# A change to a kernel

A Trainium2 kernel in raw Bass. Each change is traced through the code before it is run; then its result is given, and at the end why.

## The inputs

From the reference program:

~~~python
D_MODEL = 1024
BATCH = 1
SEQ = 1024
DEPTH = 1
CHUNK = 64
QBLK = 128
N_MEM = 256
HEAD_DIM = 64
FOX_HEADS = 8
FOX_W = FOX_HEADS * HEAD_DIM
SWA_HEADS = 8
SWA_KV_HEADS = 2
SWA_Q_W = SWA_HEADS * HEAD_DIM
SWA_KV_W = SWA_KV_HEADS * HEAD_DIM
WINDOW = 128
WINDOW_CHUNKS = WINDOW // CHUNK
MEM_HEADS = 4
MEM_HEAD_DIM = 128
MEM_W = MEM_HEADS * MEM_HEAD_DIM
N_BRANCH = 3
ROPE_THETA = 10000.0
D_FF = ((8 * D_MODEL + 3 * 256 - 1) // (3 * 256)) * 256
EPS = 1e-6
IN_SPLITS = (FOX_W, FOX_W, FOX_W, FOX_HEADS, SWA_Q_W, SWA_KV_W, SWA_KV_W, MEM_W, N_BRANCH * D_MODEL)
D_IN = sum(IN_SPLITS)
kernel_name = 'hybrid_fox_swa_memxattn_gated_block'
_drawn_inputs = setup_inputs
def setup_inputs(seed: int = 0) -> dict:
    key = jax.random.key(seed)
    ks = jax.random.split(key, 20)
    f32 = jnp.float32
    def nrm(k, shape, fan_in):
        return jax.random.normal(k, shape, f32) * (fan_in ** -0.5)
    def gain(k, dim):
        return 1.0 + 0.05 * jax.random.normal(k, (DEPTH, dim), f32)
    return {
        'x': jax.random.normal(ks[0], (BATCH, SEQ, D_MODEL), f32),
        'mem': jax.random.normal(ks[1], (BATCH, N_MEM, D_MODEL), f32),
        'g_mix_pre': gain(ks[2], D_MODEL),
        'g_mix_post': gain(ks[3], D_MODEL),
        'w_in': nrm(ks[4], (DEPTH, D_MODEL, D_IN), D_MODEL),
        'b_fgate': 3.0 + 0.5 * jax.random.normal(ks[5], (DEPTH, FOX_HEADS), f32),
        'b_branch': 0.02 * jax.random.normal(ks[6], (DEPTH, N_BRANCH * D_MODEL), f32),
        'sinks': 0.5 * jax.random.normal(ks[7], (DEPTH, SWA_HEADS), f32),
        'g_mem': gain(ks[8], D_MODEL),
        'w_mem_kv': nrm(ks[9], (DEPTH, D_MODEL, 2 * MEM_W), D_MODEL),
        'w_o_fox': nrm(ks[10], (DEPTH, FOX_W, D_MODEL), FOX_W),
        'w_o_swa': nrm(ks[11], (DEPTH, SWA_Q_W, D_MODEL), SWA_Q_W),
        'w_o_mem': nrm(ks[12], (DEPTH, MEM_W, D_MODEL), MEM_W),
        'w_out': nrm(ks[13], (DEPTH, D_MODEL, D_MODEL), D_MODEL),
        'g_ffn_pre': gain(ks[14], D_MODEL),
        'g_ffn_post': gain(ks[15], D_MODEL),
        'w_ffn_in': nrm(ks[16], (DEPTH, D_MODEL, 2 * D_FF), D_MODEL),
        'w_ffn_out': nrm(ks[17], (DEPTH, D_FF, D_MODEL), D_FF),
    }
def setup_inputs(seed=0):
    import zlib
    import numpy as np
    out = dict(_drawn_inputs(seed))
    spreads = {}
    factors = {'b_branch': 8.0, 'sinks': 64.0, 'g_mem': 2.951}
    for name, (base, spread) in spreads.items():
        noise = np.random.default_rng([zlib.crc32(name.encode()), seed]).standard_normal(out[name].shape)
        drawn = base * np.exp(spread * noise) if base else spread * noise
        out[name] = __import__('jax').numpy.asarray(drawn.astype(out[name].dtype))
    for name, factor in factors.items():
        out[name] = (out[name] * factor).astype(out[name].dtype)
    return out
~~~

## The kernel

This version passes the check below. Parts that the changes do not touch are left out, as marked.

~~~python
from contextlib import ExitStack
import numpy as np
import concourse.bass as bass
from concourse import mybir
F32, F32R, BF16 = mybir.dt.float32, mybir.dt.float32r, mybir.dt.bfloat16
ALU, ACT, AX = mybir.AluOpType, mybir.ActivationFunctionType, mybir.AxisListType
P = 128
D = 1024
S = 1024
KD = D // P
NT = S // P
HALF = 512
# ... lines 13 to 19 left out
FOX, SWA, MEM = 0, 1, 2
# ... lines 21 to 24 left out
    def sb(self, name, shape, dtype=F32, side=None):
        return self.stack.enter_context(self.nc.sbuf_tensor(name, shape, dtype, side=side))
    def ps(self, name, shape, dtype=F32):
        return self.stack.enter_context(self.nc.psum_tensor(name, shape, dtype))
    def sem(self, name):
        made = self.nc.alloc_semaphore(name)
        Kit.sems.append(made)
        return made
# ... lines 33 to 37 left out
def f32(ap):
    return ap.bitcast(F32)
# ... lines 40 to 52 left out
class Projection:
    def __init__(self, kit, T, name, nb, turns, col, before=None):
        self.T, self.nb, self.turns, self.col, self.before = T, nb, turns, col, before
# ... lines 56 to 73 left out
    def split_high(self, act, turn, b):
# ... lines 75 to 79 left out
        act.activation(W.view(W.hi, b), W.view(W.raw, b), ACT.Copy).then_inc(W.hi_ready, 1)
    def split_low(self, dve, turn, b):
        W = self.W
        dve.wait_ge(W.hi_ready, turn * self.nb + b + 1)
        dve.tensor_tensor(W.view(W.lo, b), W.view(W.raw, b), f32(W.view(W.hi, b)),
                          ALU.subtract).then_inc(W.lo_ready, 1)
    def project(self, pe, turn, first, last):
        W, T = self.W, self.T
        if isinstance(turn, int) and turn == 0 and first == 0 < last and self.before:
            had = self.before
            if had.before:
                pe.wait_ge(had.kept, had.turns * 2 * had.nb + 2)
        for n in range(first, last):
            b, half, k = n // (2 * KD), (n // KD) % 2, n % KD
            if n % (2 * KD) == 0:
                pe.wait_ge(W.lo_ready, turn * self.nb + b + 1)
            if k == 0:
                pe.wait_ge(self.kept, turn * (2 * self.nb) + 2 * b + half + 1)
# ... lines 98 to 102 left out
    def keep(self, act, turn, n):
        act.wait_ge(self.done, turn * (2 * self.nb) + n + 1)
        act.activation(self.T.raw[:, n // 2, HALF * (n % 2):HALF * (n % 2 + 1)], self.T.proj_ps[:, n % 2, :],
                       ACT.Copy).then_inc(self.kept, 1)
    def swap_halves(self, sp, turn, b):
        raw, rot = self.T.raw, self.T.rot
        sp.wait_ge(self.kept, (turn * self.nb + b) * 2 + 2 + 2)
        for q in range(4):
            sp.dma_start(rot[32 * q:32 * q + 32, b, :], raw[32 * (q ^ 1):32 * (q ^ 1) + 32, b, :])\
                .then_inc(self.rot_loaded[b], 16)
    def rope(self, pool, turn, b):
        raw, rot = self.T.raw[:, b, :], self.T.rot[:, b, :]
        pool.wait_ge(self.rot_loaded[b], 64 * (turn + 1))
        pool.tensor_tensor(raw, raw, self.T.rope[:, 0, :], ALU.mult).then_inc(self.roped, 1)
        pool.tensor_tensor(rot, rot, self.T.rope[:, 1, :], ALU.mult).then_inc(self.roped, 1)
        pool.wait_ge(self.roped, (turn * self.nb + b) * 3 + 2)
        pool.tensor_tensor(raw, raw, rot, ALU.add).then_inc(self.roped, 1)
def normalise_stage(nc, T):
    with ExitStack() as stack:
        kit = Kit(nc, stack)
# ... lines 123 to 129 stand in the diff
        turned_ps = kit.ps("turned_ps", [P, 4, HALF])
        kv_ps = kit.ps("kv_ps", [P, 2, HALF])
        loaded = [kit.sem(f"nat_loaded{i}") for i in range(4)]
# ... lines 133 to 139 left out
        W = Weights(kit, "wkv", 3, D, T.w_raw, T.w_hi, T.w_lo)
# ... lines 141 to 148 left out
        def _(sp):
# ... lines 150 to 154 left out
            for t, (src, *_) in enumerate(tiles):
# ... lines 156 to 158 left out
                if t == 0:
                    sp.dma_start(gains[:, 0, :], T.d["g_mem"][0:1, :].to_broadcast([P, D])).then_inc(g_loaded, 16)
                    sp.dma_start(T.ident[:], T.d["ident"]).then_inc(consts_loaded, 16)
                if t == 1:
                    sp.dma_start(gains[:, 1, :], T.d["g_mix_pre"][0:1, :].to_broadcast([P, D])).then_inc(g_loaded, 16)
# ... lines 164 to 167 left out
        def _(act):
# ... lines 169 to 174 left out
            def split_w(n):
# ... lines 176 to 178 left out
                act.activation(W.view(W.hi, n % 3), W.view(W.raw, n % 3), ACT.Copy).then_inc(W.hi_ready, 1)
            def keep_kv(n):
                act.wait_ge(kv_done, n + 1)
                act.activation(T.mem_kv[:, n, :], kv_ps[:, n % 2, 0:N_MEM], ACT.Copy).then_inc(kv_kept, 1)
            square(0)
            square(1)
            for t, (_, _, hi, _, at) in enumerate(tiles):
# ... lines 186 to 189 left out
                for b in range(2):
                    act.wait_ge(turned, 2 * t + b + 1)
                    act.activation(hi[:, 4 * b:4 * b + 4, P * at:P * (at + 1)],
                                   turned_ps[:, (2 * t + b) % 4, :].rearrange("p (c n) -> p c n", c=4),
                                   ACT.Copy).then_inc(hi_done, 1)
# ... lines 195 to 207 left out
        def _(dve):
# ... lines 209 to 217 left out
            for t, (_, _, hi, lo, at) in enumerate(tiles):
                if t < n_kv:
                    dve.wait_ge(W.hi_ready, t + 1)
                    dve.tensor_tensor(W.view(W.lo, t % 3), W.view(W.raw, t % 3), f32(W.view(W.hi, t % 3)),
                                      ALU.subtract).then_inc(W.lo_ready, 1)
                if t + 1 < n_tiles:
                    scale(t + 1)
                for b in range(2):
                    dve.wait_ge(hi_done, 2 * t + b + 1)
                    cut = (slice(None), slice(4 * b, 4 * b + 4), slice(P * at, P * (at + 1)))
                    dve.tensor_tensor(lo[cut],
                                      turned_ps[:, (2 * t + b) % 4, :].rearrange("p (c n) -> p c n", c=4),
                                      f32(hi[cut]), ALU.subtract).then_inc(lo_done, 1)
# ... lines 231 to 262 left out
def shared_stage(nc, T):
    with ExitStack() as stack:
        kit = Kit(nc, stack)
        blocks = [COL["flog"], COL["sk"], COL["sv"]]
        nb = len(blocks)
        mine = Projection(kit, T, "sh", nb, 1, lambda turn, b: blocks[b])
        W, done = mine.W, mine.done
        mq = T.projection[MEM] = Projection(kit, T, "mem", 2, 2, lambda turn, b: COL["mq"] + (2 * turn + b) * P, mine)
        ps = kit.ps("shared_ps", [P, 2, 2, HALF])
        turn_ps = kit.ps("shared_turn_ps", [P, 2, HALF])
        nh = 8
        z, az, ez, sp_, lf, ones, cum, cum8 = (kit.sb(n, [nh, S]) for n in (
# ... lines 275 to 281 stand in the diff
        kept = kit.sem("shared_kept")
        rot_loaded, roped = kit.sem("shared_rot_loaded"), kit.sem("shared_roped")
        mem_hi_done, mem_done = kit.sem("mem_hi_done"), kit.sem("mem_split_done")
# ... lines 285 to 288 left out
        def _(sp):
            for n in range(nb):
# ... lines 291 to 297 left out
            for q in range(4):
                sp.dma_start(rot[32 * q:32 * q + 32, :], raw[32 * (q ^ 1):32 * (q ^ 1) + 32, 0, :])\
# ... lines 300 to 306 left out
        def _(act):
# ... lines 308 to 310 left out
            act.activation(T.mk_hi[:], T.mem_kv[:, 0:4, :], ACT.Copy).then_inc(mem_hi_done, 1)
            for b in range(2):
                act.wait_ge(turned, b + 1)
                act.activation(T.mv_hi[:, 2 * b:2 * b + 2, :, :],
                               turn_ps[:, b, :].rearrange("p (h t d) -> p h t d", h=2, t=2),
                               ACT.Copy).then_inc(mem_hi_done, 1)
# ... lines 317 to 326 left out
            for n in range(2):
                for h in range(2):
                    act.wait_ge(done, 2 * (n + 1) + h + 1)
                    act.activation(raw[:, n, HALF * h:HALF * (h + 1)], ps[:, 1 - n, h, :],
                                   ACT.Copy).then_inc(kept, 1)
# ... lines 332 to 334 left out
            for kv in range(2):
                for half in range(2):
                    act.activation(T.k1[64 * half:64 * half + 64, kv, :], raw[64 * kv:64 * kv + 64, 0, :],
                                   ACT.Copy).then_inc(k_hi, 1)
            for b in range(2):
                act.wait_ge(turned, 2 + b + 1)
                act.activation(T.v[:, :, 4 * b:4 * b + 4, 0, :],
                               turn_ps[:, b, :].rearrange("p (t h d) -> p h t d", t=4, h=2),
                               ACT.Copy).then_inc(v_hi, 1)
# ... lines 344 to 346 left out
        def _(dve):
# ... lines 348 to 351 left out
            dve.tensor_tensor(T.mk_lo[:], T.mem_kv[:, 0:4, :], f32(T.mk_hi[:]), ALU.subtract).then_inc(mem_done, 1)
            for b in range(2):
                dve.wait_ge(mem_hi_done, b + 2)
                dve.tensor_tensor(T.mv_lo[:, 2 * b:2 * b + 2, :, :],
                                  turn_ps[:, b, :].rearrange("p (h t d) -> p h t d", h=2, t=2),
                                  f32(T.mv_hi[:, 2 * b:2 * b + 2, :, :]), ALU.subtract).then_inc(mem_done, 1)
            dve.wait_ge(small_loaded, 48)
            dve.tensor_scalar(T.sink_raw[:], T.sink[:], 1.0 / T.scale[SWA], None, ALU.mult).then_inc(mem_done, 1)
            dve.wait_ge(gate_act, 4)
            dve.scalar_tensor_tensor(out=lf[:], in0=z[:], scalar=0.0, in1=sp_[:],
                                     op0=ALU.min, op1=ALU.subtract).then_inc(gate_dve, 1)
# ... lines 363 to 365 left out
            dve.tensor_scalar(cum8[:], cum[:], -1.0 / T.scale[FOX], None, ALU.mult).then_inc(gate_dve, 2)
# ... lines 367 to 370 left out
            dve.tensor_tensor(rot[:], rot[:], T.rope[:, 1, :], ALU.mult).then_inc(roped, 1)
            dve.wait_ge(roped, 2)
            dve.tensor_tensor(raw[:, 0, :], raw[:, 0, :], rot[:], ALU.add).then_inc(roped, 1)
            for kv in range(2):
                dve.wait_ge(k_hi, 2 * kv + 2)
                rows = slice(64 * kv, 64 * kv + 64)
                for half in range(2):
                    dve.tensor_tensor(T.k2[64 * half:64 * half + 64, kv, :], raw[rows, 0, :],
                                      f32(T.k1[rows, kv, :]), ALU.subtract).then_inc(k_done, 1)
            for b in range(2):
                dve.wait_ge(v_hi, b + 1)
                dve.tensor_tensor(T.v[:, :, 4 * b:4 * b + 4, 1, :],
                                  turn_ps[:, b, :].rearrange("p (t h d) -> p h t d", t=4, h=2),
                                  f32(T.v[:, :, 4 * b:4 * b + 4, 0, :]), ALU.subtract).then_inc(v_done, 1)
        @block.tensor
        def _(pe):
# ... lines 387 to 393 left out
            for n in range(nb):
# ... lines 395 to 407 left out
            for b in range(2):
                for t in range(4):
                    at = P * (4 * b + t)
# ... lines 411 to 417 stand in the diff
    turns = {FOX: 4, SWA: 2, MEM: 2}[branch]
    nb = {FOX: 3, SWA: 2, MEM: 2}[branch]
    heads = {FOX: 2, SWA: 4, MEM: 2}[branch]
    chunks = {FOX: 1, SWA: 2, MEM: 2}[branch]
    units = [(a, g) for a in range(heads) for g in range(NT // 2)]
    NU = len(units)
    NQ = 2 * NU
    def keys(i):
        return {FOX: (0, i + 1), SWA: (max(i - 1, 0), i + 1), MEM: (0, 2)}[branch]
# ... lines 427 to 449 left out
    maxima_of = [len(x) if branch == FOX or w[0] != w[1] else 1 for x, w in zip(pieces, widths)]
    first_bank = [sum(banks_of[:n]) for n in range(NU + 1)]
    first_max = [sum(maxima_of[:n]) for n in range(NU + 1)]
    NB, NM = first_bank[NU], first_max[NU]
    RS = 3
    STEPS = NU + 4
    PROBS = 3
    bank = lambda it, n: (n if branch == FOX else it * NB + n) % RS
    unit_of_chunk = NU // chunks
    places, start_groups = 2 * (NU + 2), START[branch]
    def plan(n_blocks):
        left = n_blocks * 2 * KD - start_groups
        fill_at = [start_groups + (left * p) // places for p in range(places + 1)]
        split_before = {b: max(0, next(t for t in range(STEPS) if fill_at[2 * t + 2] > 2 * KD * b) - 2)
                        for b in range(n_blocks)}
        return fill_at, split_before
# ... lines 466 to 473 stand in the diff
        kept, raw, roped = own.kept, T.raw, own.roped
        coming = None
        if branch == MEM:
            coming = T.projection[SWA] = Projection(kit, T, "swa", 2, 2,
                                                    lambda turn, b: COL["sq"] + (2 * turn + b) * P, own)
        if branch == SWA:
            coming = T.projection[FOX] = Projection(
                kit, T, "fox", 3, 4, lambda turn, b: turn * P + (COL["fq"], COL["fk"], COL["fv"])[b], own)
        prob = kit.sb(name + "_prob", [P, PROBS, 2, S if branch == FOX else 2 * P])
# ... lines 483 to 489 stand in the diff
        top = kit.sb(name + "_top", [P, 2, 2, 2])
        top2 = kit.sb(name + "_top2", [P, 2, 2])
        if branch == MEM:
            q_hi, q_lo = (kit.sb("mem_" + n, [P, heads, S], F32R) for n in ("q_hi", "q_lo"))
            k_hi, k_lo, v_hi, v_lo = T.mk_hi, T.mk_lo, T.mv_hi, T.mv_lo
        else:
            q_both = kit.sb(name + "_q", [P, heads, S], F32R)
        if branch == SWA:
            k1, k2, v = T.k1, T.k2, T.v
        if branch == FOX:
            k1 = kit.sb("fox_k1", [P, 2, S], F32R)
            k2 = kit.sb("fox_k2", [P, S], F32R)
            v = kit.sb("fox_v", [P, 2, NT, 2, HD], F32R)
            cum_b = kit.sb("fox_cum", [P, 2, S])
        score_ps = kit.ps(name + "_score_ps", [P, RS, HALF])
        turn_ps = kit.ps(name + "_turn_ps", [P, 2, HALF])
# ... lines 506 to 511 stand in the diff
        topped = kit.sem(name + "_topped")
        negated = kit.sem(name + "_negated")
        exped = kit.sem(name + "_exped")
# ... lines 515 to 520 left out
        pt_lo_done = kit.sem(name + "_pt_lo_done")
        pv_done = kit.sem(name + "_pv_done")
        lower_kept = kit.sem(name + "_lower_kept")
        out_done = kit.sem(name + "_out_done")
# ... lines 525 to 534 stand in the diff
            if turns > 2:
                with engine.Fori(0, turns - 1) as it:
                    body(it, own, it + 1)
            else:
                for it in range(turns - 1):
                    body(it, own, it + 1)
            body(turns - 1, coming, 0)
        @block.sync
        def _(sp):
            for c in range(chunks):
                sp.sem_inc(stored[c], 1)
            def load_cum(turn, a, wait):
                sp.wait_ge(maxed, wait)
                sp.dma_start(cum_b[:, a, :], T.cum_dram[bass.ds(turn * 2 + a, 1), :].to_broadcast([P, S]))\
                    .then_inc(cum_loaded[a], 16)
            def body(it, nxt, turn, later, later_turn):
                if branch == FOX:
                    load_cum(it, 1, it * NM + RS)
                if branch == SWA:
                    own.swap_halves(sp, it, 1)
                for b in range(later.nb if later else 0):
                    later.load(sp, later_turn, b)
                    if b == 1 and nxt.rot_loaded:
                        nxt.swap_halves(sp, turn, 0)
                if branch == FOX and nxt:
                    load_cum(turn, 0, it * NM + first_max[NU // 2] + RS)
                for c in range(chunks):
                    sp.wait_ge(out_done, it * NU + (c + 1) * unit_of_chunk + 1)
                    sp.dma_start(out_dram[bass.ds(P * (it * chunks + c), P), :], out_sb[:, c, :])\
                        .then_inc(stored[c], 16)
            if branch == FOX:
                load_cum(0, 0, RS)
            if turns > 2:
                with sp.Fori(0, turns - 2) as it:
# ... lines 569 to 576 stand in the diff
                act.sem_inc(coming.kept, 2)
            act.sem_inc(exped, 2 * RS)
            def unpack(it, c):
                if c == 1:
                    act.wait_ge(scored, it * NB + 1)
                rows, swapped = slice(64 * c, 64 * c + 64), slice(64 - 64 * c, P - 64 * c)
                if branch == FOX:
                    act.wait_ge(kept, it * 2 * nb + 4 + 2)
                    act.activation(q_both[rows, c, :], raw[rows, 0, :], ACT.Copy).then_inc(act_unpacked, 1)
                    act.activation(k1[swapped, c, :], raw[rows, 1, :], ACT.Copy).then_inc(act_unpacked, 1)
                if branch == SWA:
                    act.wait_ge(roped, (it * nb + c + 1) * 3)
                    for h in range(2):
                        act.activation(q_both[64 * h:64 * h + 64, 2 * c + h, :], raw[64 * h:64 * h + 64, c, :],
                                       ACT.Copy).then_inc(act_unpacked, 1)
                if branch == MEM:
                    act.wait_ge(kept, (it * nb + c) * 2 + 2 + 2)
                    act.activation(q_hi[:, c, :], raw[:, c, :], ACT.Copy).then_inc(act_unpacked, 1)
            def unpack_values(it):
                act.wait_ge(pv_done, it * NU + 1)
                for b in range(2):
# ... lines 598 to 604 stand in the diff
                    i = 2 * units[u][1] + q
                    nk = P * (keys(i)[1] - keys(i)[0])
                    p = prob[:, u % PROBS, q, 0:nk]
                    n, c = bank(it, first_bank[u]), 2 * P * q
                    act.activation(p, p if branch == FOX else score_ps[:, n, c:c + nk], ACT.Exp,
                                   bias=neg[:, u % 2, q:q + 1], scale=scale,
                                   accum_out=den[:, u % 2, q:q + 1]).then_inc(exped, 1)
                if branch == SWA:
                    head = heads * it + units[u][0]
                    act.activation(esink[:, u % 2, :], neg[:, u % 2, :], ACT.Exp,
                                   bias=T.sink[:, head:head + 1]).then_inc(sunk, 1)
            def split_hi(it, u):
                for s, pack in enumerate(packs[u]):
                    n, w = first_pack[u] + s, width_of(pack)
                    act.wait_ge(turned, it * NS + n + 1)
                    act.activation(pt_hi[:, u % 2, s, 0:w], turn_ps[:, n % 2, 0:w], ACT.Copy).then_inc(pt_hi_done, 1)
            def keep_lower(it, u):
                if branch != MEM:
                    act.wait_ge(pv_done, it * NU + u + 2)
                    act.activation(tmp[:, u % 2, :], out_ps[64:P, 0:2 * P], ACT.Copy).then_inc(lower_kept, 1)
            def body(it, nxt, turn):
                fill_at, split_before = plan(nxt.nb) if nxt else (None, None)
                kept_halves = 0
# ... lines 628 to 654 stand in the diff
        def _(dve):
            dve.sem_inc(maxed, RS)
            dve.sem_inc(pt_lo_done, 2)
            dve.sem_inc(out_done, 1)
            def low(out, whole, high):
                dve.tensor_tensor(out, whole, f32(high), ALU.subtract).then_inc(dve_unpacked, 1)
            def unpack(it, c):
                rows, swapped = slice(64 * c, 64 * c + 64), slice(64 - 64 * c, P - 64 * c)
                if c == 1:
                    dve.wait_ge(scored, it * NB + 1)
                if branch == FOX:
                    n = it * DVE_U + DVE_EARLY * c
                    dve.wait_ge(kept, it * 2 * nb + 4 + 2)
                    dve.tensor_copy(k1[rows, c, :], raw[rows, 1, :]).then_inc(dve_unpacked, 1)
                    dve.wait_ge(act_unpacked, it * ACT_U + 2 * c + 1)
                    low(q_both[swapped, c, :], raw[rows, 0, :], q_both[rows, c, :])
                    dve.wait_ge(dve_unpacked, n + 1)
                    low(k2[rows, :], raw[rows, 1, :], k1[rows, c, :])
                if branch == SWA:
                    for h in range(2):
                        mine, other = slice(64 * h, 64 * h + 64), slice(64 - 64 * h, P - 64 * h)
                        dve.wait_ge(act_unpacked, it * ACT_U + 2 * c + h + 1)
                        low(q_both[other, 2 * c + h, :], raw[mine, c, :], q_both[mine, 2 * c + h, :])
                if branch == MEM:
                    dve.wait_ge(act_unpacked, it * ACT_U + c + 1)
# ... lines 680 to 689 stand in the diff
                if branch == FOX:
                    if g == 0:
                        dve.wait_ge(cum_loaded[a], 16 * it + 16)
# ... lines 693 to 720 left out
            def normalise(it, u):
                dve.wait_ge(exped, it * NQ + 2 * u + 2 + 2 * RS)
                total = den
                if branch == SWA:
                    dve.wait_ge(sunk, it * NU + u + 1)
                    dve.tensor_tensor(den2[:, u % 2, :], den[:, u % 2, :], esink[:, u % 2, :],
                                      ALU.add).then_inc(summed, 1)
                    dve.wait_ge(summed, it * NU + u + 1)
                    total = den2
                dve.reciprocal(inv[:, u % 2, :], total[:, u % 2, :]).then_inc(inverted, 1)
                dve.wait_ge(inverted, it * NU + u + 1)
# ... lines 732 to 736 left out
            def split_lo(it, u):
                for s, pack in enumerate(packs[u]):
                    n, w = first_pack[u] + s, width_of(pack)
                    dve.wait_ge(pt_hi_done, it * NS + n + 1)
                    dve.tensor_tensor(pt_lo[:, u % 2, s, 0:w], turn_ps[:, n % 2, 0:w], f32(pt_hi[:, u % 2, s, 0:w]),
                                      ALU.subtract).then_inc(pt_lo_done, 1)
            def keep_out(it, u):
                a, g = units[u]
                at = slice(2 * P * g, 2 * P * (g + 1))
# ... lines 746 to 751 stand in the diff
                else:
                    dve.wait_ge(lower_kept, it * NU + u + 1)
                    rows = slice(64 * (a % 2), 64 * (a % 2) + 64)
                    dve.tensor_tensor(out_sb[rows, chunk, at], out_ps[0:64, 0:2 * P], tmp[:, u % 2, :],
                                      ALU.add).then_inc(out_done, 1)
            def body(it, nxt, turn):
                split_before = plan(nxt.nb)[1] if nxt else None
# ... lines 759 to 781 stand in the diff
            if branch == SWA:
                own.rope(pool, 0, 1)
                own.rope(pool, 1, 0)
                own.rope(pool, 1, 1)
            if branch == MEM:
                coming.rope(pool, 0, 0)
        @block.tensor
        def _(pe):
            pe.sem_inc(scored, 1)
            pe.sem_inc(pv_done, 1)
            def turn_values(it):
                pe.wait_ge(kept, (it + 1) * 2 * nb + 2)
                pe.wait_ge(pt_lo_done, it * NS + 2)
                for b in range(2):
                    for t in range(4):
                        mm = pe.transpose(turn_ps[:, b, P * t:P * (t + 1)],
                                          raw[:, 2, P * (4 * b + t):P * (4 * b + t + 1)], T.ident[:])
                    mm.then_inc(v_turned, 1)
            def scores(it, u):
                a, g = units[u]
                if u == 0:
# ... lines 803 to 810 stand in the diff
                    k0 = keys(2 * g + q)[0]
                    cut = slice(P * (2 * g + q), P * (2 * g + q + 1))
                    at = slice(P * k0 + c, P * k0 + c + w)
                    n = first_bank[u] + b
                    if branch == FOX:
# ... lines 816 to 819 left out
                    if branch == MEM:
# ... lines 821 to 823 left out
                    else:
                        rows = slice(64 * (a % 2), 64 * (a % 2) + 64)
                        kk1, kk2 = (k1[:, a, at], k2[rows, at]) if branch == FOX else \
# ... lines 827 to 834 left out
                    if branch == FOX or q == 1:
                        mm.then_inc(scored, 1)
            def transposes(it, u):
                g = units[u][1]
                pe.wait_ge(normed, it * NQ + 2 * u + 2)
                for s, pack in enumerate(packs[u]):
                    n = first_pack[u] + s
                    pe.wait_ge(pt_lo_done, it * NS + n + 1)
                    for j, a, b, to in pack:
                        for q in range(a // P, b // P):
                            at = P * (j - keys(2 * g + q)[0])
                            c = to + P * q - a
                            mm = pe.transpose(turn_ps[:, n % 2, c:c + P], prob[:, u % PROBS, q, at:at + P],
                                              T.ident[:])
                    mm.then_inc(turned, 1)
# ... lines 850 to 856 stand in the diff
                for s, j, a, b, to in parts:
                    first, last = (s, j, a, b, to) == parts[0], (s, j, a, b, to) == parts[-1]
                    out, hi, lo = out_ps[:, a:b], pt_hi[:, u % 2, s, to:to + b - a], pt_lo[:, u % 2, s, to:to + b - a]
                    if branch == MEM:
                        mm = product(pe, out, v_hi[:, heads * it + head, j, :], v_lo[:, heads * it + head, j, :],
                                     hi, lo, start=first, stop=last)
                    else:
                        vv = v[:, head if branch == FOX else it, j, :, :].rearrange("p a d -> p (a d)")
# ... lines 865 to 867 left out
            def body(it, nxt, turn):
                fill_at = plan(nxt.nb)[0] if nxt else None
                scores(it, 0)
                if branch == FOX:
                    turn_values(it)
                if nxt:
                    nxt.project(pe, turn, 0, start_groups)
                for t in range(STEPS - 1):
                    if 2 <= t < NU + 2:
                        transposes(it, t - 2)
                    if nxt and t < NU + 2:
                        nxt.project(pe, turn, fill_at[2 * t], fill_at[2 * t + 1])
                    if t >= 3:
                        outputs(it, t - 3)
                    if nxt and t < NU + 2:
                        nxt.project(pe, turn, fill_at[2 * t + 1], fill_at[2 * t + 2])
# ... lines 884 to 889 stand in the diff
        NJ = KD
        KO = 4
        width = (KD + KO) * P
        W = Weights(kit, "wmg", 2, width, T.w_raw, T.w_hi, T.w_lo)
        o_hi, o_lo = (kit.sb(n, [P, 2, KO, S], F32R) for n in ("branch_hi", "branch_lo"))
        o_raw = kit.sb("branch_raw", [P, S])
# ... lines 896 to 912 left out
        def _(sp):
            def load(b, j, s, n):
                if n is not None:
                    sp.wait_ge(W.lo_ready, n - 1)
                sp.dma_start(W.view(W.raw, s, 0, KD * P).rearrange("p (k n) -> p k n", k=KD),
                             w_in[:, :, bass.ds(j * P + (COL["glog"] + b * D), P)]).then_inc(W.loaded[s], 16)
# ... lines 919 to 940 left out
        def _(act):
            def split_w(s, n):
                act.wait_ge(W.loaded[s], n * 16 + (32 - 16 * s))
                act.activation(W.view(W.hi, s), W.view(W.raw, s), ACT.Copy).then_inc(W.hi_ready, 1)
# ... lines 945 to 955 left out
            def split_branch(b, it):
                act.wait_ge(raw_loaded, it * 16 + ((b - 1) * KO * 16 + 16))
                act.sem_inc(waited, 1)
                act.activation(o_hi[:, b % 2, bass.ds(it, 1), :].rearrange("p a s -> p (a s)"), o_raw[:],
                               ACT.Copy).then_inc(o_hi_done, 1)
# ... lines 961 to 967 left out
            for c in range(KO):
                act.activation(o_hi[:, 0, c, :], T.merged[:, c, :], ACT.Copy).then_inc(o_hi_done, 1)
# ... lines 970 to 975 left out
        def _(dve):
            dve.sem_inc(weighted, 2)
            def split_w(s, n):
                dve.wait_ge(W.hi_ready, n + 1)
                dve.tensor_tensor(W.view(W.lo, s), W.view(W.raw, s), f32(W.view(W.hi, s)),
                                  ALU.subtract).then_inc(W.lo_ready, 1)
# ... lines 982 to 996 left out
            def split_branch(b, it):
                dve.wait_ge(o_hi_done, it + (b * KO + 1))
                cut = bass.ds(it, 1)
                dve.tensor_tensor(o_lo[:, b % 2, cut, :].rearrange("p a s -> p (a s)"), o_raw[:],
                                  f32(o_hi[:, b % 2, cut, :]).rearrange("p a s -> p (a s)"),
                                  ALU.subtract).then_inc(o_lo_done, 1)
# ... lines 1003 to 1008 left out
            for c in range(KO):
                dve.wait_ge(o_hi_done, c + 1)
                dve.tensor_tensor(o_lo[:, 0, c, :], T.merged[:, c, :], f32(o_hi[:, 0, c, :]),
                                  ALU.subtract).then_inc(o_lo_done, 1)
# ... lines 1013 to 1042 left out
def output_stage(nc, T):
    with ExitStack() as stack:
        kit = Kit(nc, stack)
# ... lines 1046 to 1050 left out
        turn_ps = kit.ps("out_turn_ps", [P, 2, HALF])
        gains = kit.sb("out_gains", [P, 2, D])
# ... lines 1053 to 1091 left out
        def _(sp):
            for n, (_, j) in enumerate(slots):
# ... lines 1094 to 1097 left out
                if n == 2:
                    for i, name in enumerate(("g_mix_post", "g_ffn_pre")):
                        sp.dma_start(gains[:, i, :], T.d[name][0:1, :].to_broadcast([P, D])).then_inc(g_loaded, 16)
# ... lines 1101 to 1104 left out
        def _(act):
            def split_w(n):
# ... lines 1107 to 1109 left out
                act.activation(W.view(W.hi, n % 3), W.view(W.raw, n % 3), ACT.Copy).then_inc(W.hi_ready, 1)
# ... lines 1111 to 1124 left out
            def split_h(t):
                for b in range(2):
                    act.wait_ge(turned, 2 * t + b + 1)
                    act.activation(T.h2_hi[:, 4 * b:4 * b + 4, P * t:P * (t + 1)],
                                   turn_ps[:, b, :].rearrange("p (c n) -> p c n", c=4),
                                   ACT.Copy).then_inc(h_hi_done, 1)
            for j in range(KD):
                act.activation(m_hi[:, j, :], T.merged[:, j, :], ACT.Copy).then_inc(m_hi_done, 1)
# ... lines 1133 to 1159 left out
        def _(dve):
            def split_w(n):
                dve.wait_ge(W.hi_ready, n + 1)
                dve.tensor_tensor(W.view(W.lo, n % 3), W.view(W.raw, n % 3), f32(W.view(W.hi, n % 3)),
                                  ALU.subtract).then_inc(W.lo_ready, 1)
# ... lines 1165 to 1179 left out
            def renormalise(t):
                dve.wait_ge(rooted_x1, t + 1)
                dve.scalar_tensor_tensor(out=normed[:, t % 2, :], in0=x1[:, t, :], scalar=stat[:, t, 4:5],
                                         in1=gains[:, 1, :], op0=ALU.mult, op1=ALU.mult).then_inc(renormed, 1)
            def split_h(t):
                for b in range(2):
                    dve.wait_ge(h_hi_done, 2 * t + b + 1)
                    cut = (slice(None), slice(4 * b, 4 * b + 4), slice(P * t, P * (t + 1)))
                    dve.tensor_tensor(T.h2_lo[cut], turn_ps[:, b, :].rearrange("p (c n) -> p c n", c=4),
                                      f32(T.h2_hi[cut]), ALU.subtract).then_inc(h_lo_done, 1)
            for j in range(KD):
                dve.wait_ge(m_hi_done, j + 1)
                dve.tensor_tensor(m_lo[:, j, :], T.merged[:, j, :], f32(m_hi[:, j, :]),
                                  ALU.subtract).then_inc(m_lo_done, 1)
# ... lines 1194 to 1227 left out
def ffn_stage(nc, T):
    with ExitStack() as stack:
        kit = Kit(nc, stack)
# ... lines 1231 to 1253 left out
        stored = [kit.sem("out_stored0"), kit.sem("out_stored1")]
# ... lines 1255 to 1260 left out
        def _(sp):
# ... lines 1262 to 1273 left out
            sp.dma_start(gain[:], T.d["g_ffn_post"][0:1, :].to_broadcast([P, D])).then_inc(g_loaded, 16)
# ... lines 1275 to 1277 left out
            for t in range(NT):
                sp.wait_ge(finished, t + 1)
                sp.dma_start(out[t], final[:, t % 2, :]).then_inc(stored[t % 2], 16)
# ... lines 1281 to 1283 left out
        def _(act):
            def split_w(g, i, sem=None, value=None):
# ... lines 1286 to 1288 left out
                act.activation(W.view(W.hi, i % 3), W.view(W.raw, i % 3), ACT.Copy).then_inc(W.hi_ready, 1)
# ... lines 1290 to 1319 left out
        def _(dve):
            dve.sem_inc(gated, 2)
            dve.sem_inc(added, 4)
            def split_w(g, i):
                dve.wait_ge(W.hi_ready, g * 6 + (i + 1))
                dve.tensor_tensor(W.view(W.lo, i % 3), W.view(W.raw, i % 3), f32(W.view(W.hi, i % 3)),
                                  ALU.subtract).then_inc(W.lo_ready, 1)
            def halves(g, i):
                for h in range(2):
# ... lines 1329 to 1334 left out
                    dve.tensor_tensor(u_lo[:, i, at], u[:, h, :], f32(u_hi[:, i, at]),
                                      ALU.subtract).then_inc(u_lo_done, 1)
# ... lines 1337 to 1361 left out
            for t in range(NT):
# ... lines 1363 to 1366 left out
                if t >= 2:
                    dve.wait_ge(stored[t % 2], 16 * (t // 2))
# ... lines 1369 to 1418 left out
def build_program(nc, drams):
    T = Shared()
    Kit.sems = []
    T.d = drams
    T.scale = {FOX: HD ** -0.5, SWA: HD ** -0.5, MEM: 128 ** -0.5}
    T.cum_dram = nc.dram_tensor("cum_scratch", (8, S), F32, kind="Internal").ap()
    T.out_dram = [nc.dram_tensor(f"branch_scratch{b}", (4 * P, S), F32, kind="Internal").ap() for b in range(3)]
    with ExitStack() as whole:
        kit = Kit(nc, whole)
        T.ident = kit.sb("ident", [P, P])
        T.minus_half = kit.sb("minus_half", [P, 1])
        T.ident_bf = kit.sb("ident_bf", [P, P], BF16)
# ... lines 1431 to 1443 stand in the diff
                T.rot = kit2.sb("rot", [P, 2, S])
                T.rope = kit2.sb("rope_sb", [P, 2, S])
                T.sink, T.sink_raw = kit2.sb("sink", [P, 8]), kit2.sb("sink_unscaled", [P, 8])
                T.k1, T.k2 = kit2.sb("swa_k1", [P, 2, S], F32R), kit2.sb("swa_k2", [P, 2, S], F32R)
                T.v = kit2.sb("swa_v", [P, 2, NT, 2, HD], F32R)
                with ExitStack() as memory:
# ... lines 1450 to 1458 left out
                    attention_stage(nc, T, MEM)
                attention_stage(nc, T, SWA)
# ... lines 1461 to 1497 left out
~~~

## The check

Each version is built for the chip and then run in the instruction-level simulator with its race detector on. The run must end, and the outputs must be finite and agree with the reference within bounds. A version can fail by a data race, a semaphore race, a deadlock, NaN or inf, wrong values, a read of memory that it has not written, or a refusal by the build. The simulator fills memory that was never written with NaN and refuses most reads of bytes that still belong to an earlier tile.

## Change 1, to the kernel above

~~~diff
--- before.py
+++ after.py
@@ -123,7 +123,7 @@
         nat = kit.sb("nat", [P, 4, D])
         normed = T.rot
         junk = T.raw[:, 0, :]
-        gains = kit.sb("gains", [P, 2, D])
+        gains = T.out_sb
         ssq = kit.sb("ssq", [P, 10])
         msq = kit.sb("msq", [P, 10])
         rstd = kit.sb("rstd", [P, 10])
@@ -275,7 +275,7 @@
             "z", "abs_z", "exp_z", "softplus", "log_forget", "ones_row", "cum", "cum_scaled"))
         bias = kit.sb("forget_bias", [nh, 1])
         raw = T.rot
-        rot = kit.sb("shared_rot", [P, S])
+        rot = T.out_sb[:, 0, :]
         small_loaded = kit.sem("small_loaded")
         gate_act, gate_dve = kit.sem("gate_act"), kit.sem("gate_dve")
         cum_stored = kit.sem("cum_stored")
@@ -411,7 +411,7 @@
                     mm = pe.transpose(turn_ps[:, b, P * t:P * (t + 1)], raw[:, 1, at:at + P], T.ident[:])
                 mm.then_inc(turned, 1)
             mq.project(pe, 0, KD // 2, mq.groups)
-START = {FOX: 8, SWA: 2, MEM: 2}
+START = {FOX: 5, SWA: 2, MEM: 2}
 def attention_stage(nc, T, branch):
     name = ("fox", "swa", "mem")[branch]
     scale = T.scale[branch]
@@ -466,8 +466,8 @@
     def halves_by(fill_at, t):
         return fill_at[min(2 * t, places)] // KD
     step_with = lambda n: next(t for t in range(STEPS) if halves_by(plan(nb)[0], t) >= n)
-    early_at = {FOX: step_with(4), SWA: max(step_with(2) + 3, NU // 2), MEM: max(step_with(2), NU // 2)}[branch]
-    late_at = {FOX: 0, SWA: 5, MEM: 1}[branch]
+    early_at = {FOX: step_with(4), SWA: max(step_with(2) + 5, NU // 2), MEM: max(step_with(2), NU // 2)}[branch]
+    late_at = {FOX: 1, SWA: 6, MEM: 1}[branch]
     with ExitStack() as stack:
         kit = Kit(nc, stack)
         own = T.projection[branch]
@@ -483,7 +483,7 @@
         n_packs = max(len(x) for x in packs)
         pt_hi = kit.sb(name + "_pt_hi", [P, 2, n_packs, HALF], F32R)
         pt_lo = kit.sb(name + "_pt_lo", [P, 2, n_packs, HALF], F32R)
-        out_sb = kit.sb(name + "_out", [P, chunks, S])
+        out_sb = T.out_sb
         tmp = kit.sb(name + "_tmp", [64, 2, 2 * P]) if branch != MEM else None
         neg, den, den2, inv, esink = (kit.sb(f"{name}_{n}", [P, 2, 2]) for n in
                                       ("neg", "den", "den2", "inv", "esink"))
@@ -506,6 +506,8 @@
         out_ps = kit.ps(name + "_out_ps", [P, HALF])
         act_unpacked = kit.sem(name + "_act_unpacked")
         dve_unpacked = kit.sem(name + "_dve_unpacked")
+        v_hi_done = kit.sem(name + "_v_hi_done")
+        v_lo_done = kit.sem(name + "_v_lo_done")
         v_turned = kit.sem(name + "_v_turned")
         scored = kit.sem(name + "_scored")
         maxed = kit.sem(name + "_maxed")
@@ -525,10 +527,8 @@
         stored = [kit.sem(f"{name}_stored{c}") for c in range(chunks)]
         cum_loaded = [kit.sem(f"{name}_cum_loaded{a}") for a in range(2)]
         waited = kit.sem(name + "_waited")
-        ACT_U = {FOX: 6, SWA: 4, MEM: 2}[branch]
-        DVE_U = {FOX: 8, SWA: 4, MEM: 2}[branch]
         ACT_EARLY, DVE_EARLY = {FOX: (2, 3), SWA: (2, 2), MEM: (1, 1)}[branch]
-        ACT_LATE, DVE_LATE = 2 * ACT_EARLY, 2 * DVE_EARLY
+        ACT_U, DVE_U = 2 * ACT_EARLY, 2 * DVE_EARLY
         out_dram = T.out_dram[branch]
         block = stack.enter_context(nc.Block())
         def over_turns(engine, body):
@@ -569,8 +569,9 @@
                     body(it, own, it + 1, own, it + 2)
             body(turns - 2, own, turns - 1, coming, 0)
             body(turns - 1, coming, 0, coming, 1)
-            for c in range(chunks):
-                sp.wait_ge(stored[c], 16 * turns + 1)
+            if branch == FOX:
+                for store in [(stored[0], 16 * turns + 1), *T.stores]:
+                    sp.wait_ge(*store)
         @block.scalar
         def _(act):
             if coming:
@@ -598,7 +599,7 @@
                     act.wait_ge(v_turned, it * 2 + b + 1)
                     act.activation(v[:, :, 4 * b:4 * b + 4, 0, :],
                                    turn_ps[:, b, :].rearrange("p (t h d) -> p h t d", t=4, h=2),
-                                   ACT.Copy).then_inc(act_unpacked, 1)
+                                   ACT.Copy).then_inc(v_hi_done, 1)
             def exp(it, u):
                 act.wait_ge(negated, it * NU + u + 1)
                 for q in range(2):
@@ -628,27 +629,28 @@
                 for t in range(STEPS):
                     if t >= 4:
                         keep_lower(it, t - 4)
-                    if t == late_at:
-                        unpack(it, 1)
                     if nxt:
                         for b in range(nxt.nb):
                             if split_before[b] == t:
                                 nxt.split_high(act, turn, b)
-                        while kept_halves < halves_by(fill_at, t):
-                            if kept_halves == 0:
-                                act.wait_ge(dve_unpacked, it * DVE_U + (DVE_LATE if branch == FOX else DVE_EARLY))
-                            if kept_halves == 2:
-                                act.wait_ge(dve_unpacked, it * DVE_U + DVE_LATE)
-                            nxt.keep(act, turn, kept_halves)
-                            kept_halves += 1
-                        if t == early_at and nxt == own:
-                            unpack(turn, 0)
                     if 2 <= t < NU + 2:
                         split_hi(it, t - 2)
                     if t < NU:
                         exp(it, t)
                     if branch == FOX and t == 0:
                         unpack_values(it)
+                    if t == late_at:
+                        unpack(it, 1)
+                    if nxt:
+                        while kept_halves < halves_by(fill_at, t):
+                            if kept_halves == 0:
+                                act.wait_ge(dve_unpacked, it * DVE_U + (DVE_U if branch == FOX else DVE_EARLY))
+                            if kept_halves == 2:
+                                act.wait_ge(dve_unpacked, it * DVE_U + DVE_U)
+                            nxt.keep(act, turn, kept_halves)
+                            kept_halves += 1
+                        if t == early_at and nxt == own:
+                            unpack(turn, 0)
             unpack(0, 0)
             over_turns(act, body)
         @block.vector
@@ -680,10 +682,10 @@
                     low(q_lo[:, c, :], raw[:, c, :], q_hi[:, c, :])
             def unpack_values(it):
                 for b in range(2):
-                    dve.wait_ge(act_unpacked, it * ACT_U + ACT_LATE + b + 1)
-                    low(v[:, :, 4 * b:4 * b + 4, 1, :],
-                        turn_ps[:, b, :].rearrange("p (t h d) -> p h t d", t=4, h=2),
-                        v[:, :, 4 * b:4 * b + 4, 0, :])
+                    dve.wait_ge(v_hi_done, it * 2 + b + 1)
+                    dve.tensor_tensor(v[:, :, 4 * b:4 * b + 4, 1, :],
+                                      turn_ps[:, b, :].rearrange("p (t h d) -> p h t d", t=4, h=2),
+                                      f32(v[:, :, 4 * b:4 * b + 4, 0, :]), ALU.subtract).then_inc(v_lo_done, 1)
             def maxima(it, u):
                 a, g = units[u]
                 tops = top[:, u % 2, :, 0]
@@ -746,6 +748,8 @@
                 chunk = u // unit_of_chunk
                 if u % unit_of_chunk == 0:
                     dve.wait_ge(stored[chunk], 16 * it + 1)
+                    if isinstance(it, int) and it == 0 and T.stores:
+                        dve.wait_ge(*T.stores[chunk])
                 if branch == MEM:
                     dve.wait_ge(pv_done, it * NU + u + 2)
                     dve.tensor_copy(out_sb[:, chunk, at], out_ps[:, 0:2 * P]).then_inc(out_done, 1)
@@ -759,23 +763,26 @@
                 for t in range(STEPS):
                     if t >= 4:
                         keep_out(it, t - 4)
-                    if t == late_at:
-                        unpack(it, 1)
+                    if nxt and t == 0:
+                        nxt.split_low(dve, turn, 0)
                     if t < NU:
                         maxima(it, t)
-                    if nxt:
-                        for b in range(nxt.nb):
-                            if split_before[b] == t:
-                                nxt.split_low(dve, turn, b)
-                        if t == early_at and nxt == own:
-                            unpack(turn, 0)
+                    for b in range(1, nxt.nb if nxt else 0):
+                        if split_before[b] == t:
+                            nxt.split_low(dve, turn, b)
                     if 2 <= t < NU + 2:
                         split_lo(it, t - 2)
                     if branch == FOX and t == 0:
                         unpack_values(it)
                     if 1 <= t <= NU:
                         normalise(it, t - 1)
+                    if t == late_at:
+                        unpack(it, 1)
+                    if t == early_at and nxt == own:
+                        unpack(turn, 0)
             unpack(0, 0)
+            if branch == FOX:
+                dve.wait_ge(*T.stores[0])
             over_turns(dve, body)
         @block.gpsimd
         def _(pool):
@@ -803,8 +810,8 @@
                     pe.wait_ge(act_unpacked, it * ACT_U + ACT_EARLY)
                     pe.wait_ge(dve_unpacked, it * DVE_U + DVE_EARLY)
                 if u == NU // 2:
-                    pe.wait_ge(act_unpacked, it * ACT_U + ACT_LATE)
-                    pe.wait_ge(dve_unpacked, it * DVE_U + DVE_LATE)
+                    pe.wait_ge(act_unpacked, it * ACT_U + ACT_U)
+                    pe.wait_ge(dve_unpacked, it * DVE_U + DVE_U)
                 if branch != FOX:
                     pe.wait_ge(exped, it * NQ + 2 * u + 2)
                 for q, c, w, b, to in pieces[u]:
@@ -850,7 +857,7 @@
             def outputs(it, u):
                 head = units[u][0]
                 if u == 0 and branch == FOX:
-                    pe.wait_ge(dve_unpacked, it * DVE_U + DVE_U)
+                    pe.wait_ge(v_lo_done, it * 2 + 2)
                 pe.wait_ge(out_done, it * NU + u + 1)
                 pe.wait_ge(pt_lo_done, it * NS + first_pack[u + 1] + 2)
                 parts = [(s, *part) for s, pack in enumerate(packs[u]) for part in pack]
@@ -884,6 +891,7 @@
                     if t + 1 < NU:
                         scores(it, t + 1)
             over_turns(pe, body)
+    T.stores = [(sem, 16 * turns + 1) for sem in stored] + (T.stores if branch == SWA else [])
 def merge_stage(nc, T):
     with ExitStack() as stack:
         kit = Kit(nc, stack)
@@ -1431,13 +1439,14 @@
         T.masks_bf = kit.sb("masks_bf", [P, 3 * P], BF16)
         T.w_raw = kit.sb("w_raw", [P, 3 * D])
         T.w_hi, T.w_lo = kit.sb("w_hi", [P, 3 * D], F32R), kit.sb("w_lo", [P, 3 * D], F32R)
-        T.projection = {}
+        T.projection, T.stores = {}, []
         with ExitStack() as first:
             kit1 = Kit(nc, first)
             T.h_hi, T.h_lo = (kit1.sb(n, [P, KD, S], F32R) for n in ("h_hi", "h_lo"))
             projected = first.enter_context(ExitStack())
             kit5 = Kit(nc, projected)
             T.raw = kit5.sb("raw", [P, 3, S])
+            T.out_sb = kit5.sb("branch_out", [P, 2, S])
             T.proj_ps = kit5.ps("proj_ps", [P, 2, HALF])
             with ExitStack() as early:
                 kit2 = Kit(nc, early)
~~~

### Trace

1. The diff, hunk by hunk.
- normalise: `gains` becomes `T.out_sb` [P,2,S], same shape since D = S.
- shared: `rot` becomes `T.out_sb[:, 0, :]`.
- START[FOX] goes 8 to 5. SWA `early_at` gets +5 and `late_at` 6; FOX `late_at` becomes 1.
- attention: `out_sb = T.out_sb`; new semaphores `v_hi_done`, `v_lo_done`; ACT_U and DVE_U for FOX go 6/8 to 4/6; ACT_LATE and DVE_LATE are gone.
- sync: the final store waits remain only in FOX and include `T.stores`.
- act body: late unpack, `keep` and early unpack move behind `split_hi`, `exp` and the values.
- DVE body: block 0's `split_low` goes ahead of `maxima`; both unpacks go last. `keep_out` and FOX's prologue wait on `T.stores`.
- PE: constants renamed; `outputs` waits on `v_lo_done`.
- `T.stores` is built after each stage; `T.out_sb` is allocated in kit5.

2. Space. `T.out_sb` is 8 KiB. Normalise drops an 8 KiB `gains`, so net zero. MEM and SWA drop 8 KiB, net zero. Shared drops 4, so +4; FOX drops 4, so +4. FOX after: weights 36, h 64, raw 12, out 8, prob 24, pt 2x16, tmp 2, q 8, k1 8, k2 4, v 8, cum 8, constants about 1.5, near 216 KiB. Before it was near 212, already above the 208 KiB that remains with the 16 KiB DMA scratch reserved, so this builder evidently gives more than that. Shared holds 121.5 of base, rot and rope 16, k1/k2/v 24, eight [8,S] rows 32 and memory tensors whose shapes are left out. Neither exact limit nor the shared total can be formed; both known figures stay below 224 KiB physical.

3. Does an earlier user of `T.out_sb` still hold it? The gains are read in normalise, and `rot` in shared by `dve.tensor_tensor(raw[:, 0, :], raw[:, 0, :], rot[:], ALU.add)`. MEM's first writer is DVE `keep_out` at t=4, on the same queue in a later block. The rot DMA has landed before DVE's multiply reads it (its wait is in unprinted lines, unchanged). Indexing `rot[32*q:32*q+32, :]` on the 2-D view is legal.

4. Could `T.stores[chunk]` be out of range or name the wrong store? `chunks` is FOX 1, SWA 2, MEM 2. After MEM the list has two pairs with value 16*2+1 = 33: one `sem_inc` and two DMAs of 16. SWA at `it == 0` unrolls with Python ints, so u=0 waits pair 0 and u=8 waits pair 1. After SWA: two SWA pairs plus two MEM pairs. FOX runs it=0..2 as `Fori`, so the isinstance test is false there; the prologue `dve.wait_ge(*T.stores[0])` covers chunk 0, its only chunk. SWA's chunk 0 store itself follows MEM's through `keep_out`. The 33 target can only be met by both full DMA increments.

5. Who protects the DRAM scratch and the release of `T.out_sb`? MEM and SWA no longer wait at block end. FOX waits `(stored[0], 65)` and all four older pairs: 1 + 4*16 = 65. All branches are therefore stored before merge reads them.

6. Counts. FOX act increments two per `unpack`, so four per turn; DVE does a copy and two `low`, so six. SWA 4/4 and MEM 2/2 agree. For FOX turn 1, c=0: n = 6, and `dve.wait_ge(dve_unpacked, n + 1)` is met by its own copy, not by a value split any more. Values: two `v_hi_done` per turn, DVE waits it*2+b+1, PE waits `v_lo_done` it*2+2. The WAR on `v` keeps `pv_done` it*NU+1.

7. Can transposes overwrite `turn_ps` before the values are read? For n=0 and 1 `pt_lo_done` is already satisfied by the initial two and the last turn. `transposes(it, 0)` also waits `normed`, which by its use follows `normalise(it, 0)` at DVE t=1, behind `unpack_values` at t=0; the writing lines are left out. DVE is strict FIFO in the Trainium skill's PSUM page, and the DVE subtract had waited for act's read. That protection is kept.

8. FOX fill. START 5 gives fill = 5 + 43p//20: p=2 is 9, p=6 is 17, p=12 is 30, p=14 is 35, p=20 is 48. So half 0 is kept at t=1, and `early_at` is 7. PE crosses group 16 in step 2 and needs half 0 kept. Act's `keep` at t=1 sits behind `exp(1)` and `unpack(it,1)`, and waits `dve_unpacked` it*6+6. DVE gets there after `maxima(1)` and `normalise(0)`, needing from PE scores 0 and 1 and the value transposes, all issued by the end of PE step 0. No cycle. `split_before` is 0, 0, 4, so `split_low(…, 0)` at t=0 and the loop from 1 miss no block; with `nxt` None the range is empty.

9. Does the moved `keep` deadlock elsewhere? `keep` at step t now follows `split_hi(t-2)`, which needs `transposes(t-2)`, the first thing PE does in step t. Half h needs half h-2 kept. At most about 4.3 groups go into a step, under 8, so PE cannot reach half h before step t. Step 9's half 2 in SWA with FOX coming (2 + 46p//36) fits too. DVE's `split_low(0)` ahead of `maxima(0)` needs act's `split_high(0)`, which act also runs ahead of `exp(0)`.

10. SWA. fill = 2 + 30p//36; step_with(2) = 9, `early_at` = 14, `late_at` = 6. Half 2 comes at t=14 (t=9 with FOX coming), after t=6, with the wait on 4*it+4. Scores u=8 are issued at PE step 7; they need DVE's t=6 unpack, whose inputs are scores 6, transposes 4 and outputs 2, all earlier on PE. The `roped` wait depends on sync and Pool. In turn 1 `swap_halves(sp, 1, 1)` follows turn 0's stores, which await DVE's last `keep_out`, before turn 1's steps. Early unpack at 14 writes heads 0 and 1 of `q_both`, last read by u<8; `exp(14)` precedes it.

11. MEM: `early_at` 5, `late_at` 1. Half 0 is kept at t=2 and waits 2*it+1, half 2 at t=8 waits 2*it+2. Scores u=4 at PE step 3 need only t=1 work. FOX's early unpack at 7 writes c=0 of q and k1, read by u<4, and half 3 is kept in the loop just ahead of it. Late c=1 waits `scored` it*NB+1, all earlier scores.

12. Weighing. No fault was found. The riskiest access is DVE's write of the shared `out_sb` while a previous stage's store reads it, closed by `dve.wait_ge(*T.stores[chunk])` and FOX's prologue wait. The remaining doubt is the 4 KiB growth in shared and FOX, plus six more semaphores against a total that is not printed. The forecast is that the version passes.

Verdict before the run: it passes the check (chance of passing: 86 in 100).

### Result

The version passed the check.

## Why change 1 passed

A near version deadlocked:

~~~text
DeadlockException: Deadlock detected!
simulate(): machine quiescent with 16 timeline(s) still parked — deadlock:
  Core 0: DVE waits for ACT, ACT waits for DVE.
  The program has branches, so an instruction said to be still to come may never run.
  Core 0: DVE is stuck at I-4377 (TensorTensor, kernel.py:662): fox_act_unpacked (Sem214) is 4 and must be >= 5. ACT I-4035 (Activation, kernel.py:600) adds 1 on each pass of its loop, and ACT is stuck in that loop at I-4043; 9 more instructions would add to it.
  Core 0: ACT is stuck at I-4043 (Activation, kernel.py:610): fox_negated (Sem220) is 1 and must be >= 2. DVE I
~~~

From that version to this one (the hunks that bear on the fault; 2 others are left out):

~~~diff
--- before.py
+++ after.py
@@ -507,4 +507,6 @@
         act_unpacked = kit.sem(name + "_act_unpacked")
         dve_unpacked = kit.sem(name + "_dve_unpacked")
+        v_hi_done = kit.sem(name + "_v_hi_done")
+        v_lo_done = kit.sem(name + "_v_lo_done")
         v_turned = kit.sem(name + "_v_turned")
         scored = kit.sem(name + "_scored")
@@ -526,8 +528,6 @@
         cum_loaded = [kit.sem(f"{name}_cum_loaded{a}") for a in range(2)]
         waited = kit.sem(name + "_waited")
-        ACT_U = {FOX: 6, SWA: 4, MEM: 2}[branch]
-        DVE_U = {FOX: 8, SWA: 4, MEM: 2}[branch]
         ACT_EARLY, DVE_EARLY = {FOX: (2, 3), SWA: (2, 2), MEM: (1, 1)}[branch]
-        ACT_LATE, DVE_LATE = 2 * ACT_EARLY, 2 * DVE_EARLY
+        ACT_U, DVE_U = 2 * ACT_EARLY, 2 * DVE_EARLY
         out_dram = T.out_dram[branch]
         block = stack.enter_context(nc.Block())
@@ -600,5 +600,5 @@
                     act.activation(v[:, :, 4 * b:4 * b + 4, 0, :],
                                    turn_ps[:, b, :].rearrange("p (t h d) -> p h t d", t=4, h=2),
-                                   ACT.Copy).then_inc(act_unpacked, 1)
+                                   ACT.Copy).then_inc(v_hi_done, 1)
             def exp(it, u):
                 act.wait_ge(negated, it * NU + u + 1)
@@ -683,8 +683,8 @@
             def unpack_values(it):
                 for b in range(2):
-                    dve.wait_ge(act_unpacked, it * ACT_U + ACT_LATE + b + 1)
-                    low(v[:, :, 4 * b:4 * b + 4, 1, :],
-                        turn_ps[:, b, :].rearrange("p (t h d) -> p h t d", t=4, h=2),
-                        v[:, :, 4 * b:4 * b + 4, 0, :])
+                    dve.wait_ge(v_hi_done, it * 2 + b + 1)
+                    dve.tensor_tensor(v[:, :, 4 * b:4 * b + 4, 1, :],
+                                      turn_ps[:, b, :].rearrange("p (t h d) -> p h t d", t=4, h=2),
+                                      f32(v[:, :, 4 * b:4 * b + 4, 0, :]), ALU.subtract).then_inc(v_lo_done, 1)
             def maxima(it, u):
                 a, g = units[u]
@@ -858,5 +858,5 @@
                 head = units[u][0]
                 if u == 0 and branch == FOX:
-                    pe.wait_ge(dve_unpacked, it * DVE_U + DVE_U)
+                    pe.wait_ge(v_lo_done, it * 2 + 2)
                 pe.wait_ge(out_done, it * NU + u + 1)
                 pe.wait_ge(pt_lo_done, it * NS + first_pack[u + 1] + 2)
~~~

The fragile place is FOX's value split at `t == 0`. The diff puts it ahead of `unpack(it, 1)`, which now runs in step 1, after `maxima` and `normalise` on DVE and after `exp` on ACT.

The near version still counted all ACT copies in one semaphore, with values last: `ACT_LATE + b + 1` = 4 + 0 + 1 = 5 in turn 0. By then ACT had made 2 increments from `unpack(0, 0)` and 2 from the values, which is 4. The fifth lay in `unpack(it, 1)`, behind `exp(it, 1)`. That `exp` needs `negated` at 2, from `maxima(1)`, which stands behind the DVE's blocked wait. The message shows both ends: `fox_act_unpacked` 4 of 5 and `fox_negated` 1 of 2.

In this version ACT increments `v_hi_done`, and DVE waits `v_hi_done, it * 2 + b + 1`, that is 1 and 2 in turn 0. Only value copies raise it, so the order of the late unpack no longer matters. PE likewise waits `v_lo_done, it * 2 + 2`. The other semaphores then count 2 and 3 per half, 4 and 6 per turn. The kernel before the change had the late unpack at FOX step 0 ahead of the values, so 5 was right there.

The deciding rule comes from the code: a threshold below the total, on a counter shared by several groups of increments, assumes the order of those groups.

On a chip. No chip run of this version is shown, and a pass in the simulator leaves that open.

The trace in hindsight. The forecast was right. Steps 6 and 8 decided it: values count 2 per turn on their own semaphores, the unpacks 4 and 6, and no cycle forms at step 1. Neither step says that values now precede the late unpack, which is the order that breaks a shared count. One clause of step 6 misleads: in turn 1, c=0, the wait on `n + 1` was met by the DVE's own copy before the change too (n = 8, wait 9), so "not by a value split any more" names no real difference; the forecast does not rest on it. Step 2 relied on an unprinted `n_packs` of 4, step 3 on an unprinted wait for the rot load, and step 7 on left-out `normed` lines. The pass settles the doubts about 4 KiB of growth and six more semaphores for this build, and shows no race on the shared `out_sb` in the simulator.

To carry over. When a group of increments is moved past another on the same semaphore, recount every threshold in the new order and see whether the missing increment sits behind a wait on the blocked engine; a semaphore per group removes the dependence.
